# A change to a kernel

A Trainium2 kernel in Tile. Each change is traced through the code before it is run; then its result is given, and at the end why.

## The inputs

From the reference program:

~~~python
D_MODEL = 1024
BATCH = 1
SEQ = 1024
DEPTH = 1
CHUNK = 64
EPS = 1e-6
N_MOD = 6
D_HGRN = 512
D_S5 = 256
D_LRU = 256
D_MIX = D_HGRN + D_S5 + D_LRU
HGRN_HEADS = 4
HGRN_DK = D_HGRN // HGRN_HEADS
S5_GROUP = 16
S5_GROUPS = D_S5 // S5_GROUP
S5_STATE = 64
S5_DT_MIN = 0.001
S5_DT_MAX = 0.1
LRU_BLOCKS = 4
LRU_BLOCK = D_LRU // LRU_BLOCKS
CONV_W = 4
LRU_C = 8.0
PEER_HEADS = 8
N_KEYS = 128
N_EXPERTS = N_KEYS * N_KEYS
PEER_DQ = 256
PEER_TOPK = 16
PEER_BLOCK = 128
IN_COLS = 4 * D_HGRN + D_S5 + 2 * D_LRU
IN_SPLITS = (D_HGRN, 2 * D_HGRN, 3 * D_HGRN, 4 * D_HGRN, 4 * D_HGRN + D_S5, 4 * D_HGRN + D_S5 + D_LRU)
kernel_name = 'hybrid_hgrn2_s5_rglru_peer_adaln'
~~~

The reference program's inputs, by name, type and shape:

~~~text
x: float32 [1, 1024, 1024]
c: float32 [1, 1024]
w_mod: float32 [1, 1024, 6144]
b_mod: float32 [1, 6144]
g_mix: float32 [1, 1024]
w_in: float32 [1, 1024, 2816]
hgrn_lb_logits: float32 [1, 512]
s5_a_re: float32 [1, 16, 64]
s5_a_im: float32 [1, 16, 64]
s5_b_re: float32 [1, 16, 64, 16]
s5_b_im: float32 [1, 16, 64, 16]
s5_c_re: float32 [1, 16, 16, 64]
s5_c_im: float32 [1, 16, 16, 64]
s5_log_dt: float32 [1, 16]
s5_d: float32 [1, 256]
s5_w_glu: float32 [1, 256, 256]
s5_b_glu: float32 [1, 256]
lru_conv_w: float32 [1, 4, 256]
lru_conv_b: float32 [1, 256]
lru_w_a: float32 [1, 4, 64, 64]
lru_b_a: float32 [1, 256]
lru_w_x: float32 [1, 4, 64, 64]
lru_b_x: float32 [1, 256]
lru_lambda: float32 [1, 256]
g_branch: float32 [1, 1024]
w_out: float32 [1, 1024, 1024]
g_ffn: float32 [1, 1024]
peer_w_q: float32 [1, 1024, 2048]
peer_sub_keys: float32 [1, 2, 128, 128]
peer_u: float32 [1, 16384, 1024]
peer_v: float32 [1, 16384, 1024]
g_final: float32 [1024]
~~~

## The kernel

This version passes the check below.

~~~python
from contextlib import ExitStack
from itertools import chain
import math
import concourse.bass as bass
import concourse.tile as tile
from concourse import mybir
from concourse._compat import with_exitstack
from concourse.masks import make_identity
F32 = mybir.dt.float32
I32 = mybir.dt.int32
U32 = mybir.dt.uint32
U8 = mybir.dt.uint8
F32R = mybir.dt.float32r
AF = mybir.ActivationFunctionType
OP = mybir.AluOpType
AX = mybir.AxisListType
SEQ = 1024
DM = 1024
KT = DM // 128
EPS = 1e-6
BLOCKS = [1, 1, 2, 2, 2]
NTILE = SEQ // 128
DSET = [3, 4, 5]
ND = len(DSET) * 128
TBM = 256
GT = 16
GA = 8
AGB = 8
V_DVE = [5, 5, 8, 0, 0, 0, 8, 8]
PLAN = [("F", 0), ("P", 0, None), ("F", 1), ("F", 2), ("F", 3), ("F", 4), ("P", 1, 0), ("P", 2, 1), ("D",),
        ("P", 6, 2), ("P", 7, 6), ("P", None, 7), ("E",)]
NH = 4
HP = 8
TOPK = 16
NK = 128
CANDS = [(a, TOPK // (a + 1)) for a in range(TOPK)]
NCAND = sum(n for _, n in CANDS)
NEG = -3.0e38
COL_Q, COL_F, COL_I, COL_G, COL_U, COL_X, COL_Z = 0, 512, 1024, 1536, 2048, 2304, 2560
VECS = [("c", 8), ("b_mod", 48), ("g_mix", 8), ("g_branch", 8), ("g_ffn", 8), ("hgrn_lb_logits", 4),
        ("s5_d", 2), ("s5_b_glu", 2), ("lru_conv_b", 2), ("lru_b_a", 2), ("lru_b_x", 2),
        ("lru_lambda", 2), ("lru_conv_w", 8), ("s5_a_re", 8), ("s5_a_im", 8)]
@with_exitstack
def trunk(ctx, tc, x, c, w_mod, b_mod, g_mix, w_in, hgrn_lb_logits, s5_a_re, s5_a_im, s5_b_re, s5_b_im,
          s5_c_re, s5_c_im, s5_log_dt, s5_d, s5_w_glu, s5_b_glu, lru_conv_w, lru_conv_b,
          lru_w_a, lru_b_a, lru_w_x, lru_b_x, lru_lambda, g_branch, w_out, g_ffn,
          peer_w_q, peer_sub_keys, peer_u, peer_v, g_final, out):
    nc = tc.nc
    V, S, G, P_, D = nc.vector, nc.scalar, nc.gpsimd, nc.tensor, nc.sync
    src = {"c": c, "b_mod": b_mod, "g_mix": g_mix, "g_branch": g_branch, "g_ffn": g_ffn,
           "hgrn_lb_logits": hgrn_lb_logits, "s5_d": s5_d, "s5_b_glu": s5_b_glu, "lru_conv_b": lru_conv_b,
           "lru_b_a": lru_b_a, "lru_b_x": lru_b_x, "lru_lambda": lru_lambda, "lru_conv_w": lru_conv_w,
           "s5_a_re": s5_a_re, "s5_a_im": s5_a_im}
    x, w_mod, w_in, w_out, w_q = x[0], w_mod[0], w_in[0], w_out[0], peer_w_q[0]
    u_tab, v_tab, out = peer_u[0], peer_v[0], out[0]
    keep = ctx.enter_context(tc.tile_pool(name="keep", bufs=1))
    pk_ = ctx.enter_context(tc.tile_pool(name="pk", bufs=2))
    rp = ctx.enter_context(tc.tile_pool(name="rp", bufs=6))
    rctx, fctx = ExitStack(), ExitStack()
    sm = rctx.enter_context(tc.tile_pool(name="sm", bufs=2))
    ps = fctx.enter_context(tc.tile_pool(name="ps", bufs=4, space=bass.MemoryType.PSUM))
    ph = fctx.enter_context(tc.tile_pool(name="ph", bufs=2, space=bass.MemoryType.PSUM))
    pa = fctx.enter_context(tc.tile_pool(name="pa", bufs=1, space=bass.MemoryType.PSUM))
    const = fctx.enter_context(tc.tile_pool(name="const", bufs=1))
    wp = fctx.enter_context(tc.tile_pool(name="wp", bufs=3))
    xp = fctx.enter_context(tc.tile_pool(name="xp", bufs=2))
    hp_ = fctx.enter_context(tc.tile_pool(name="hp", bufs=2))
    pp = fctx.enter_context(tc.tile_pool(name="pp", bufs=1))
    t4 = fctx.enter_context(tc.tile_pool(name="t4", bufs=1))
    t2 = fctx.enter_context(tc.tile_pool(name="t2", bufs=3))
    sfp = fctx.enter_context(tc.tile_pool(name="sf", bufs=2))
    def bank():
        return ps.tile([128, 512], F32, name="bank")
    def T4():
        return t4.tile([128, 1024], F32, name="t4")
    def T2():
        return t2.tile([128, 512], F32, name="t2")
    def TS():
        return t2.tile([128, 512], F32, name="s5", bufs=5)
    def tile_n(pool, name, shape, n, **kw):
        return pool.tile([128] + shape[:-1] + [TBM], F32, name=name, **kw)[(slice(None),) * len(shape) + (slice(0, n),)]
    def mm(o, l, r, st, sp):
        P_.matmul(o, l, r, start=st, stop=sp)
    ident = keep.tile([128, 128], F32, name="ident")
    make_identity(nc, ident)
    ones = const.tile([128, 128], F32, name="ones")
    V.memset(ones, 1.0)
    epsc = keep.tile([128, 1], F32, name="epsc")
    V.memset(epsc, EPS)
    iof = keep.tile([128, 128], F32, name="iof")
    G.iota(iof, [[1, 128]], base=0, channel_multiplier=0, allow_small_or_imprecise_dtypes=True)
    rows = TS()[:, 0:128]
    V.memset(rows, 0.0)
    col = {}
    r0 = 0
    for nm, n in VECS:
        ap = src[nm]
        if nm == "lru_conv_w":
            ap = ap[0].rearrange("w (k p) -> (w k) p", p=128)
        elif nm in ("s5_a_re", "s5_a_im"):
            ap = ap[0].rearrange("(k two) s -> k (two s)", two=2)
        else:
            ap = ap.rearrange("o (k p) -> (o k) p", p=128)
        S.dma_start(out=rows[r0:r0 + n], in_=ap)
        col[nm] = r0
        r0 += n
    cols = const.tile([128, 128], F32, name="cols")
    b0 = bank()
    P_.transpose(b0[:, 0:128], rows, ident)
    V.tensor_copy(cols, b0[:, 0:128])
    def cv(nm, i=0, n=None):
        a = col[nm] + i
        return cols[:, a:a + (1 if n is None else n)]
    cond = const.tile([128, KT], F32, name="cond")
    S.activation(cond, cv("c", 0, 8), AF.Silu)
    mod = const.tile([128, 48], F32, name="mod")
    def load_w(w, c0):
        t = wp.tile([128, KT, 128], F32, name="w")
        D.dma_start(out=t, in_=w[:, c0:c0 + 128].rearrange("(k p) n -> p k n", p=128))
        return t
    def load_w2(w, k0, c0):
        t = wp.tile([128, 2, 512], F32, name="w")
        D.dma_start(out=t, in_=w[k0 * 128:(k0 + 2) * 128, c0:c0 + 512].rearrange("(k p) n -> p k n", p=128))
        return t
    def mod_rows(a):
        pm = bank()
        for k0 in range(0, KT, 2):
            w = load_w2(w_mod, k0, a * 128)
            for k in range(2):
                mm(pm, cond[:, k0 + k:k0 + k + 1].to_broadcast([128, 128]), w[:, k], k0 + k == 0, k0 + k == KT - 1)
        return pm
    def mod_cols(a):
        pm = mod_rows(a)
        for i in range(4):
            jk = TS()[:, 0:128]
            V.scalar_tensor_tensor(jk, pm[:, i * 128:i * 128 + 128], 1.0, ident, op0=OP.mult, op1=OP.mult,
                                   accum_out=mod[:, a + i:a + i + 1])
        V.tensor_tensor(mod[:, a:a + 4], mod[:, a:a + 4], cv("b_mod", a, 4), OP.add)
    for a in (0, 4, 8, 12):
        mod_cols(a)
    gmod = const.tile([128, KT], F32, name="gmod")
    V.scalar_tensor_tensor(gmod, mod[:, 8:16], 1.0, cv("g_mix", 0, 8), op0=OP.add, op1=OP.mult)
    def load_x(t):
        xt = xp.tile([128, DM], F32, name="xt")
        D.dma_start(out=xt, in_=x[t * 128:(t + 1) * 128])
        return xt
    def rstd_rows(ss, n, p=""):
        sm_ = pk_ if p else sfp
        r = sm_.tile([128, 1], F32, name=p + "rs")
        S.activation(r, ss, AF.Sqrt, bias=epsc, scale=1.0 / n)
        r2 = sm_.tile([128, 1], F32, name=p + "rs2")
        V.reciprocal(r2, r)
        return r2
    def rstd_newton(ss, n):
        nw = pk_.tile([128, 3], F32, name="nw")
        a, y, t = [nw[:, i:i + 1] for i in range(3)]
        V.tensor_scalar(a, ss, 1.0 / n, EPS, op0=OP.mult, op1=OP.add)
        V.tensor_single_scalar(t.bitcast(I32), a.bitcast(I32), 1, OP.arith_shift_right)
        V.tensor_scalar(y.bitcast(I32), t.bitcast(I32), -1.0, float(0x5F3759DF), op0=OP.mult, op1=OP.add)
        for _ in range(4):
            V.scalar_tensor_tensor(t, y, a, y, op0=OP.mult, op1=OP.mult)
            V.tensor_scalar(t, t, -0.5, 1.5, op0=OP.mult, op1=OP.add)
            V.tensor_tensor(y, y, t, OP.mult)
        return y
    def sumsq(xt, scr, p=""):
        ss = (pk_ if p else sfp).tile([128, 1], F32, name=p + "ss")
        S.activation(scr, xt, AF.Square, accum_out=ss)
        return ss
    it_ = t2.tile([128, 512], I32, name="s5", bufs=5)[:, 0:128]
    G.iota(it_, [[1, 128]], base=0, channel_multiplier=0)
    is_ = t2.tile([128, 512], I32, name="s5", bufs=5)[:, 0:128]
    G.iota(is_, [[0, 128]], base=0, channel_multiplier=1)
    xr_ = t2.tile([128, 512], I32, name="s5", bufs=5)[:, 0:128]
    V.tensor_tensor(xr_, it_, is_, OP.bitwise_xor)
    xf = TS()[:, 0:128]
    V.tensor_copy(xf, xr_)
    sf = TS()[:, 0:128]
    V.tensor_tensor(sf, it_, is_, OP.is_ge)
    xm = TS()[:, 0:128]
    V.scalar_tensor_tensor(xm, xf, 1.0, sf, op0=OP.add, op1=OP.mult)
    masks = const.tile([128, 8, 128], U8, name="masks")
    lo, hi = TS()[:, 0:128], None
    V.tensor_single_scalar(masks[:, 0], xm, 1.0, OP.is_equal)
    for m in range(7):
        b = 1 << m
        V.tensor_single_scalar(lo, xm, float(b + 1), OP.is_ge)
        V.scalar_tensor_tensor(masks[:, m + 1], xm, float(2 * b + 1), lo, op0=OP.is_lt, op1=OP.mult)
    lbt = const.tile([128, 4, 4], F32, name="lbt")
    lg = cv("hgrn_lb_logits", 0, 4)
    V.tensor_tensor(lbt[:, 0], lg, lg, OP.subtract)
    S.activation(lbt[:, 1], lbt[:, 0], AF.Exp)
    V.reciprocal(lbt[:, 2], lbt[:, 1])
    V.tensor_tensor(lbt[:, 3], lbt[:, 1], lbt[:, 2], OP.mult)
    lb = const.tile([128, 4], F32, name="lb")
    V.tensor_tensor(lb, lbt[:, 3], lbt[:, 3], OP.subtract)
    lb1 = const.tile([128, 4], F32, name="lb1")
    V.tensor_scalar(lb1, lb, -1.0, 1.0, op0=OP.mult, op1=OP.add)
    bd = const.tile([128, 4, 128], F32, name="bd")
    V.memset(bd, 0.0)
    for q in range(2):
        for e in range(2):
            S.dma_start(out=bd[64 * e:64 * e + 64, q, 64 * e:64 * e + 64], in_=lru_w_a[0, 2 * q + e])
            S.dma_start(out=bd[64 * e:64 * e + 64, 2 + q, 64 * e:64 * e + 64], in_=lru_w_x[0, 2 * q + e])
    sp = const.tile([128, 8, 2], F32, name="sp")
    lam = cv("lru_lambda", 0, 2)
    S.activation(sp[:, 0], lam, AF.Abs)
    S.activation(sp[:, 1], sp[:, 0], AF.Exp, scale=-1.0)
    V.tensor_scalar(sp[:, 2], sp[:, 1], 1.0, None, op0=OP.add)
    S.activation(sp[:, 3], sp[:, 2], AF.Ln)
    V.tensor_scalar(sp[:, 4], sp[:, 2], -1.0, 1e-30, op0=OP.add, op1=OP.max)
    V.reciprocal(sp[:, 5], sp[:, 4])
    V.tensor_tensor(sp[:, 5], sp[:, 5], sp[:, 3], OP.mult)
    V.tensor_tensor(sp[:, 5], sp[:, 5], sp[:, 1], OP.mult)
    V.tensor_single_scalar(sp[:, 6], sp[:, 2], 1.0, OP.is_equal)
    V.tensor_tensor(sp[:, 6], sp[:, 6], sp[:, 1], OP.mult)
    V.tensor_tensor(sp[:, 5], sp[:, 5], sp[:, 6], OP.add)
    V.tensor_scalar(sp[:, 7], lam, -1.0, 0.0, op0=OP.mult, op1=OP.max)
    V.tensor_tensor(sp[:, 7], sp[:, 7], sp[:, 5], OP.add)
    spp = const.tile([128, 2], F32, name="spp")
    spn = const.tile([128, 2], F32, name="spn")
    V.tensor_scalar(spp, sp[:, 7], 8.0, None, op0=OP.mult)
    V.tensor_scalar(spn, sp[:, 7], -8.0, None, op0=OP.mult)
    CW = [6.28125, 0.0019350051879882812, 3.0199159819567e-07]
    MAGIC = 12582912.0
    PI = 3.1415925
    def reduce_angle(a, n, tmp):
        V.tensor_scalar(tmp, a, 1.0 / (2.0 * math.pi), MAGIC, op0=OP.mult, op1=OP.add)
        V.tensor_scalar(tmp, tmp, MAGIC, None, op0=OP.subtract)
        for k in CW:
            V.scalar_tensor_tensor(a, tmp, -k, a, op0=OP.mult, op1=OP.add)
        V.tensor_scalar(a, a, PI, -PI, op0=OP.min, op1=OP.max)
    halfpi = const.tile([128, 1], F32, name="halfpi")
    V.memset(halfpi, math.pi / 2)
    def sincos(s_out, c_out, a, tmp):
        S.activation(s_out, a, AF.Sin)
        S.activation(tmp, a, AF.Abs)
        S.activation(c_out, tmp, AF.Sin, bias=halfpi, scale=-1.0)
    ld = const.tile([8, 2], F32, name="ld")
    S.dma_start(out=ld, in_=s5_log_dt.rearrange("o (k two) -> (o k) two", two=2))
    ldx = TS()[0:8, 0:128].rearrange("p (a b) -> p a b", a=2)
    V.tensor_copy(ldx, ld.unsqueeze(2).to_broadcast([8, 2, 64]))
    b1 = bank()
    P_.transpose(b1[:, 0:8], ldx.rearrange("k a b -> k (a b)"), ident[0:8, 0:8])
    z5 = const.tile([128, 16, 8], F32, name="z5")
    dtc, lre, lim, mag, th, sn, cs, tq, abr, abi, den, nr, zr_, zi_, ta, tb_ = [z5[:, i] for i in range(16)]
    S.activation(dtc, b1[:, 0:8], AF.Exp)
    V.tensor_single_scalar(lre, cv("s5_a_re", 0, 8), -1e-4, OP.min)
    V.tensor_copy(lim, cv("s5_a_im", 0, 8))
    V.tensor_tensor(mag, lre, dtc, OP.mult)
    S.activation(mag, mag, AF.Exp)
    V.tensor_tensor(th, lim, dtc, OP.mult)
    reduce_angle(th, 8, tq)
    sincos(sn, cs, th, tq)
    V.tensor_tensor(abr, mag, cs, OP.mult)
    V.tensor_tensor(abi, mag, sn, OP.mult)
    V.tensor_tensor(den, lre, lre, OP.mult)
    V.tensor_tensor(ta, lim, lim, OP.mult)
    V.tensor_tensor(den, den, ta, OP.add)
    V.reciprocal(den, den)
    V.tensor_scalar(nr, abr, 1.0, None, op0=OP.subtract)
    V.tensor_tensor(zr_, nr, lre, OP.mult)
    V.tensor_tensor(ta, abi, lim, OP.mult)
    V.tensor_tensor(zr_, zr_, ta, OP.add)
    V.tensor_tensor(zr_, zr_, den, OP.mult)
    V.tensor_tensor(zi_, abi, lre, OP.mult)
    V.tensor_tensor(ta, nr, lim, OP.mult)
    V.tensor_tensor(zi_, zi_, ta, OP.subtract)
    V.tensor_tensor(zi_, zi_, den, OP.mult)
    bre = TS()[:, 0:128].rearrange("p (k c) -> p k c", c=16)
    bim = TS()[:, 0:128].rearrange("p (k c) -> p k c", c=16)
    for t, a in ((bre, s5_b_re), (bim, s5_b_im)):
        S.dma_start(out=t, in_=a[0].rearrange("(k two) s c -> (two s) k c", two=2))
    bT = const.tile([128, 2, 8, 128], F32, name="bT")
    G.memset(bT, 0.0)
    zrb = zr_.unsqueeze(2).to_broadcast([128, 8, 16])
    zib = zi_.unsqueeze(2).to_broadcast([128, 8, 16])
    for ri in range(2):
        t1 = TS()[:, 0:128].rearrange("p (k c) -> p k c", c=16)
        t2_ = TS()[:, 0:128].rearrange("p (k c) -> p k c", c=16)
        V.tensor_tensor(t1, bre if ri == 0 else bim, zrb, OP.mult)
        V.tensor_tensor(t2_, bim if ri == 0 else bre, zib, OP.mult)
        bx = TS()[:, 0:256].rearrange("p (k e c) -> p k e c", e=2, c=16)
        V.memset(bx, 0.0)
        for e in range(2):
            pr = slice(64 * e, 64 * e + 64)
            V.tensor_tensor(bx[pr, :, e, :], t1[pr], t2_[pr], OP.subtract if ri == 0 else OP.add)
        bxf = bx.rearrange("p k e c -> p (k e c)")
        bb = bank()
        for q in range(2):
            P_.transpose(bb[:, q * 128:q * 128 + 128], bxf[:, q * 128:q * 128 + 128], ident)
        for k in range(8):
            pr = slice(32 * (k % 4), 32 * (k % 4) + 32)
            V.tensor_copy(bT[pr, ri, k], bb[pr, (k // 4) * 128:(k // 4) * 128 + 128])
    cT = const.tile([128, 2, 2, 128], F32, name="cT")
    for ri, a in ((0, s5_c_re), (1, s5_c_im)):
        cx = TS()[:, 0:256].rearrange("p (q e s) -> p q e s", q=2, e=2)
        V.memset(cx, 0.0)
        for g in range(16):
            S.dma_start(out=cx[16 * (g % 8):16 * (g % 8) + 16, g // 8, g % 2, :], in_=a[0, g])
        bb = bank()
        for q in range(2):
            P_.transpose(bb[:, q * 128:q * 128 + 128], cx[:, q].rearrange("p e s -> p (e s)"), ident)
        V.tensor_scalar(cT[:, ri], bb[:, 0:256].rearrange("p (q s) -> p q s", q=2),
                        1.0 if ri == 0 else -1.0, None, op0=OP.mult)
    tau = TS()[:, 0:128]
    G.iota(tau, [[1, 128]], base=1, channel_multiplier=0, allow_small_or_imprecise_dtypes=True)
    rotc = const.tile([128, 8, 128], F32, name="rotc")
    rots = const.tile([128, 8, 128], F32, name="rots")
    for half in range(2):
        angf, atf = TS(), TS()
        for k in range(4):
            kk = 4 * half + k
            V.tensor_scalar(angf[:, k * 128:k * 128 + 128], tau, th[:, kk:kk + 1], None, op0=OP.mult)
        reduce_angle(angf, 512, atf)
        kq = slice(4 * half, 4 * half + 4)
        sincos(rots[:, kq].rearrange("p k t -> p (k t)"), rotc[:, kq].rearrange("p k t -> p (k t)"), angf, atf)
    wglu = const.tile([128, 2, 256], F32, name="wglu")
    S.dma_start(out=wglu, in_=s5_w_glu[0].rearrange("(k p) n -> p k n", p=128))
    skT = const.tile([128, 2, 128], F32, name="skT")
    sk = TS()[:, 0:256].rearrange("p (a d) -> p a d", a=2)
    S.dma_start(out=sk, in_=peer_sub_keys[0].rearrange("a k d -> k a d"))
    bb = bank()
    for a in range(2):
        P_.transpose(bb[:, a * 128:a * 128 + 128], sk[:, a], ident)
    V.tensor_copy(skT, bb[:, 0:256].rearrange("p (a d) -> p a d", a=2))
    io50 = sm.tile([128, NCAND], F32, name="io50")
    G.iota(io50, [[1, NCAND]], base=0, channel_multiplier=0, allow_small_or_imprecise_dtypes=True)
    gfin = keep.tile([128, DM], F32, name="gfin")
    S.dma_start(out=gfin, in_=g_final.rearrange("(o d) -> o d", o=1).to_broadcast([128, DM]))
    state = const.tile([128, NH, 128], F32, name="state")
    V.memset(state, 0.0)
    s5s = const.tile([128, 2, 8], F32, name="s5s")
    V.memset(s5s, 0.0)
    xc_tail = const.tile([128, 2, 3], F32, name="xc_tail")
    V.memset(xc_tail, 0.0)
    lru_h = const.tile([128, 2], F32, name="lru_h")
    V.memset(lru_h, 0.0)
    bcast = {}
    x1d = tc.dram_tile([SEQ, DM], F32, name="x1d")
    h2r = tc.dram_tile([SEQ, DM], F32, name="h2r")
    h2d = tc.dram_tile([128, KT, ND], F32, name="h2d")
    gd = tc.dram_tile([ND // GT, 128, NK, GT], F32, name="gd")
    gff = const.tile([128, KT], F32, name="gff")
    def bc_row(nm, a):
        t = (keep if nm == "gt2" else const).tile([128, DM], F32, name=nm)
        for half in range(2):
            hs = slice(half * 512, half * 512 + 512)
            c0 = a * 128 + half * 512
            br = T2()
            D.dma_start(out=br, in_=b_mod[:, c0:c0 + 512].to_broadcast([128, 512]))
            V.tensor_tensor(t[:, hs], mod_rows(a + 4 * half), br, OP.add)
        bcast[nm] = t
    def late_mod():
        bc_row("gt1", 16)
        for a in (24, 28, 32, 36):
            mod_cols(a)
        V.scalar_tensor_tensor(gff, mod[:, 32:40], 1.0, cv("g_ffn", 0, 8), op0=OP.add, op1=OP.mult)
    def branch_norm(y, ks, n):
        TB = y[0].shape[-1]
        sq = [None] * len(ks)
        pb = bank()
        for i, k in enumerate(ks):
            s_ = t2.tile([128, TBM], F32, name="sq", bufs=1)[:, 0:TB]
            S.activation(s_, y[k], AF.Square)
            mm(pb[:, 0:TB], ones, s_, i == 0, i == len(ks) - 1)
        r = t2.tile([128, TBM], F32, name="rb", bufs=1)[:, 0:TB]
        S.activation(r, pb[:, 0:TB], AF.Sqrt, bias=epsc, scale=1.0 / n)
        V.reciprocal(r, r)
        for k in ks:
            V.scalar_tensor_tensor(y[k], y[k], cv("g_branch", k), r, op0=OP.mult, op1=OP.mult)
    def norm_T(xt, hT, j, sc_, sh_):
        xn = T4()
        r = rstd_rows(sumsq(xt, xn), DM)
        S.activation(xn, xt, AF.Copy, scale=r)
        for half in range(2):
            bk = bank()
            for k in range(4):
                kk = 4 * half + k
                P_.transpose(bk[:, k * 128:k * 128 + 128], xn[:, kk * 128:kk * 128 + 128], ident)
            for k in range(4):
                kk = 4 * half + k
                S.activation(hT[:, kk, j * 128:j * 128 + 128], bk[:, k * 128:k * 128 + 128], AF.Identity,
                             bias=sh_[:, kk:kk + 1], scale=sc_[:, kk:kk + 1])
    def front(t0, xts):
        NT = len(xts)
        TB = 128 * NT
        hT = tile_n(hp_, "hT", [KT, TB], TB)
        for j in range(NT):
            norm_T(xts[j], hT, j, gmod, mod[:, 0:8])
        def proj(c0):
            w = load_w(w_in, c0)
            bk = bank()
            for k in range(KT):
                mm(bk[:, 0:TB], w[:, k], hT[:, k], k == 0, k == KT - 1)
            return bk[:, 0:TB]
        f = tile_n(pp, "f", [NH, TB], TB)
        q = tile_n(pp, "q", [NH, TB], TB)
        kk_ = tile_n(pp, "kk_", [NH, TB], TB)
        v = pp.tile([128, TBM // 128, 512], F32, name="v")
        u = tile_n(pp, "u", [2, TB], TB)
        xc = pp.tile([128, 2, TBM + 3], F32, name="xc")[:, :, 0:TB + 3]
        zg = tile_n(pp, "zg", [2, TB], TB)
        for h in range(NH):
            S.activation(f[:, h], proj(COL_F + 128 * h), AF.Sigmoid)
        for h in range(NH):
            S.activation(f[:, h], f[:, h], AF.Identity, bias=lb[:, h:h + 1], scale=lb1[:, h:h + 1])
        S.activation(kk_, f, AF.Identity, bias=ones[:, 0:1], scale=-1.0)
        for h in range(NH):
            S.activation(q[:, h], proj(COL_Q + 128 * h), AF.Silu)
        vb = [bank() for _ in range(NT)]
        for k0 in range(0, KT, 2):
            w = load_w2(w_in, k0, COL_I)
            for j in range(NT):
                for k in range(2):
                    mm(vb[j], hT[:, k0 + k, j * 128:j * 128 + 128], w[:, k], k0 + k == 0, k0 + k == KT - 1)
        for j in range(NT):
            S.copy(v[:, j], vb[j])
        V.tensor_copy(xc[:, :, 0:3], xc_tail)
        for i in range(2):
            S.copy(u[:, i], proj(COL_U + 128 * i))
        for i in range(2):
            S.copy(xc[:, i, 3:], proj(COL_X + 128 * i))
        V.tensor_copy(xc_tail, xc[:, :, TB:TB + 3])
        for i in range(2):
            S.activation(zg[:, i], proj(COL_Z + 128 * i), AF.Gelu_apprx_tanh)
        E_ = G if t0 > 0 else V
        def s5_parts():
            ys = tile_n(t2, "ys", [2, TB], TB, bufs=1)
            for cc in range(NT):
                cs_ = slice(cc * 128, cc * 128 + 128)
                for qg in range(2):
                    yield
                    kq = slice(4 * qg, 4 * qg + 4)
                    wr, wi, zr, zi, t_ = [t2.tile([128, 4, 128], F32, name="s5", bufs=5) for _ in range(5)]
                    pb = [bank().rearrange("p (k t) -> p k t", k=4) for _ in range(2)]
                    for j in range(4):
                        for ri in range(2):
                            mm(pb[ri][:, j], bT[:, ri, 4 * qg + j], u[:, qg, cs_], True, True)
                    V.tensor_tensor(wr, pb[0], rotc[:, kq], OP.mult)
                    V.tensor_tensor(t_, pb[1], rots[:, kq], OP.mult)
                    V.tensor_tensor(wr, wr, t_, OP.add)
                    V.tensor_tensor(wi, pb[1], rotc[:, kq], OP.mult)
                    V.tensor_tensor(t_, pb[0], rots[:, kq], OP.mult)
                    V.tensor_tensor(wi, wi, t_, OP.subtract)
                    for k in range(4):
                        kk = 4 * qg + k
                        for ri, (zz, ww) in enumerate(((zr, wr), (zi, wi))):
                            V.tensor_tensor_scan(zz[:, k], mag[:, kk:kk + 1].to_broadcast([128, 128]), ww[:, k],
                                                 s5s[:, ri, kk:kk + 1], OP.mult, OP.add)
                    E_.tensor_tensor(wr, zr, rotc[:, kq], OP.mult)
                    E_.tensor_tensor(t_, zi, rots[:, kq], OP.mult)
                    E_.tensor_tensor(wr, wr, t_, OP.subtract)
                    E_.tensor_tensor(wi, zr, rots[:, kq], OP.mult)
                    E_.tensor_tensor(t_, zi, rotc[:, kq], OP.mult)
                    E_.tensor_tensor(wi, wi, t_, OP.add)
                    V.tensor_copy(s5s[:, 0, kq], wr[:, :, 127])
                    V.tensor_copy(s5s[:, 1, kq], wi[:, :, 127])
                    py = bank()
                    for j in range(4):
                        js = slice(32 * j, 32 * j + 32)
                        mm(py[js, 0:128], cT[:, 0, qg, js], wr[:, j], True, False)
                        mm(py[js, 0:128], cT[:, 1, qg, js], wi[:, j], False, True)
                    V.scalar_tensor_tensor(ys[:, qg, cs_], u[:, qg, cs_], cv("s5_d", qg), py[:, 0:128],
                                           op0=OP.mult, op1=OP.add)
            yield
            S.activation(ys, ys, AF.Gelu_apprx_tanh)
            for qo in range(2):
                pg = bank()
                for qi in range(2):
                    mm(pg[:, 0:TB], wglu[:, qi, qo * 128:qo * 128 + 128], ys[:, qi], qi == 0, qi == 1)
                S.activation(u[:, qo], pg[:, 0:TB], AF.Sigmoid, bias=cv("s5_b_glu", qo))
            V.tensor_tensor(u, u, ys, OP.mult)
        def lru_parts():
            xv = tile_n(t2, "lr", [2, TB], TB, bufs=4)
            ga = tile_n(t2, "lr", [2, TB], TB, bufs=4)
            gi = tile_n(t2, "lr", [2, TB], TB, bufs=4)
            aw = tile_n(t2, "lr", [2, TB], TB, bufs=4)
            for i in range(2):
                V.tensor_scalar(xv[:, i], xc[:, i, 0:TB], cv("lru_conv_w", i), cv("lru_conv_b", i),
                                op0=OP.mult, op1=OP.add)
                for w in range(1, 4):
                    V.scalar_tensor_tensor(xv[:, i], xc[:, i, w:w + TB], cv("lru_conv_w", 2 * w + i), xv[:, i],
                                           op0=OP.mult, op1=OP.add)
            yield
            for i in range(2):
                pg = bank()
                mm(pg[:, 0:TB], bd[:, i], xv[:, i], True, True)
                mm(pg[:, TB:2 * TB], bd[:, 2 + i], xv[:, i], True, True)
                S.activation(ga[:, i], pg[:, 0:TB], AF.Sigmoid, bias=cv("lru_b_a", i))
                S.activation(gi[:, i], pg[:, TB:2 * TB], AF.Sigmoid, bias=cv("lru_b_x", i))
            for i in range(2):
                S.activation(aw[:, i], ga[:, i], AF.Tanh, scale=spp[:, i:i + 1])
                S.activation(ga[:, i], ga[:, i], AF.Exp, scale=spn[:, i:i + 1])
            yield
            V.tensor_tensor(gi, gi, xv, OP.mult)
            V.tensor_scalar(xv, aw, 1.0, None, op0=OP.add)
            V.reciprocal(xv, xv)
            V.tensor_tensor(aw, aw, xv, OP.mult)
            S.activation(aw, aw, AF.Sqrt, scale=2.0)
            V.tensor_tensor(gi, gi, aw, OP.mult)
            for i in range(2):
                V.tensor_tensor_scan(xv[:, i], ga[:, i], gi[:, i], lru_h[:, i:i + 1], OP.mult, OP.add)
                V.tensor_copy(lru_h[:, i:i + 1], xv[:, i, TB - 1:TB])
            V.tensor_tensor(zg, xv, zg, OP.mult)
            yield
        yh = f
        cks = [slice(cc * 128, cc * 128 + 128) for cc in range(NT)]
        scT = []
        for cc in range(NT):
            sc_ = t2.tile([128, NH, 128], F32, name="scT", bufs=2)
            G.memset(sc_, 0.0)
            scT.append(sc_)
        def level(m):
            for cc in range(NT):
                pk = ph.tile([128, NH, 128], F32, name="pk")
                for h in range(NH):
                    mm(pk[:, h], kk_[:, h, cks[cc]], q[:, h, cks[cc]], True, True)
                V.copy_predicated(scT[cc], masks[:, m].unsqueeze(1).to_broadcast([128, NH, 128]), pk)
        parts = chain(lru_parts(), s5_parts())
        level(0)
        next(parts, None)
        V.tensor_tensor(q, q, f, OP.mult)
        pr = f
        for m in range(7):
            level(m + 1)
            next(parts, None)
            bs = 1 << m
            n = TB // (2 * bs)
            qv = q.rearrange("p h (n e b) -> p h n e b", e=2, b=bs)[:, :, :, 1]
            kv = kk_.rearrange("p h (n e b) -> p h n e b", e=2, b=bs)[:, :, :, 0]
            prv = pr.rearrange("p h (n e) -> p h n e", e=2)
            prn = sfp.tile([128, NH, TBM // (2 * bs)], F32, name=f"pr{m}", bufs=1)[:, :, 0:n]
            if bs == 1:
                qv, kv = qv[:, :, :, 0], kv[:, :, :, 0]
                V.tensor_tensor(qv, qv, prv[:, :, :, 0], OP.mult)
                V.tensor_tensor(kv, kv, prv[:, :, :, 1], OP.mult)
            else:
                V.tensor_tensor(qv, qv, prv[:, :, :, 0].unsqueeze(3).to_broadcast([128, NH, n, bs]), OP.mult)
                V.tensor_tensor(kv, kv, prv[:, :, :, 1].unsqueeze(3).to_broadcast([128, NH, n, bs]), OP.mult)
            V.tensor_tensor(prn, prv[:, :, :, 0], prv[:, :, :, 1], OP.mult)
            pr = prn
        for cc in range(NT):
            cs_ = cks[cc]
            po = bank()
            for h in range(NH):
                hs = slice(h * 128, h * 128 + 128)
                mm(po[:, hs], v[:, cc, hs], scT[cc][:, h], True, False)
                mm(po[:, hs], state[:, h], q[:, h, cs_], False, True)
            pt = bank()
            for h in range(NH):
                P_.transpose(pt[:, h * 128:h * 128 + 128], kk_[:, h, cs_], ident)
            kt = T2()
            S.copy(kt, pt)
            pst = bank()
            for h in range(NH):
                hs = slice(h * 128, h * 128 + 128)
                mm(pst[:, hs], kt[:, hs], v[:, cc, hs], True, True)
            for h in range(NH):
                V.scalar_tensor_tensor(state[:, h], state[:, h], pr[:, h, cc:cc + 1], pst[:, h * 128:h * 128 + 128],
                                       op0=OP.mult, op1=OP.add)
            sq = T2()
            S.activation(sq, po, AF.Square)
            o_ = T2()
            S.copy(o_, po)
            pn = bank()
            mm(pn, ones, sq, True, True)
            rn = T2()
            S.activation(rn, pn, AF.Sqrt, bias=epsc, scale=1.0 / 128)
            V.reciprocal(rn, rn)
            V.tensor_tensor(yh[:, :, cs_], o_.rearrange("p (h t) -> p h t", h=NH),
                            rn.rearrange("p (h t) -> p h t", h=NH), OP.mult)
        for _ in parts:
            pass
        g = tile_n(pp, "q", [NH, TB], TB)
        for h in range(NH):
            S.activation(g[:, h], proj(COL_G + 128 * h), AF.Silu)
        V.tensor_tensor(yh, yh, g, OP.mult)
        y = [yh[:, h] for h in range(NH)] + [u[:, i] for i in range(2)] + [zg[:, i] for i in range(2)]
        if t0 == 0:
            late_mod()
        branch_norm(y, [0, 1, 2, 3], 512)
        branch_norm(y, [4, 5], 256)
        branch_norm(y, [6, 7], 256)
        for half in range(2):
            po = [bank() for _ in range(NT)]
            for k0 in range(0, KT, 2):
                w = load_w2(w_out, k0, half * 512)
                for j in range(NT):
                    for k in range(2):
                        mm(po[j], y[k0 + k][:, j * 128:j * 128 + 128], w[:, k], k0 + k == 0, k0 + k == KT - 1)
            hs = slice(half * 512, half * 512 + 512)
            for j in range(NT):
                t = T2()
                V.tensor_tensor(t, po[j], bcast["gt1"][:, hs], OP.mult)
                V.tensor_tensor(xts[j][:, hs], xts[j][:, hs], t, OP.add)
        h2s = []
        h2T = tile_n(hp_, "hT", [KT, TB], TB)
        for j in range(NT):
            D.dma_start(out=x1d[(t0 + j) * 128:(t0 + j + 1) * 128], in_=xts[j])
            norm_T(xts[j], h2T, j, gff, mod[:, 24:32])
            if t0 + j in DSET:
                tk = DSET.index(t0 + j) * 128
                D.dma_start(out=h2d[:, :, tk:tk + 128], in_=h2T[:, :, j * 128:j * 128 + 128])
                h2s.append(None)
                continue
            h2 = T4()
            for half in range(2):
                bk = bank()
                for k in range(4):
                    kk = 4 * half + k
                    P_.transpose(bk[:, k * 128:k * 128 + 128], h2T[:, kk, j * 128:j * 128 + 128], ident)
                S.copy(h2[:, half * 512:half * 512 + 512], bk)
            D.dma_start(out=h2r[(t0 + j) * 128:(t0 + j + 1) * 128], in_=h2)
            h2s.append(None)
        vals = [sm.tile([128, 16, TOPK], F32, name="vals", bufs=2) for _ in range(NT)]
        inds = [sm.tile([128, 16, TOPK], U32, name="inds", bufs=2) for _ in range(NT)]
        for hpi in range(2 * HP):
            w = load_w(w_q, hpi * 128)
            bk = bank()
            for k in range(KT):
                mm(bk[:, 0:TB], w[:, k], h2T[:, k], k == 0, k == KT - 1)
            qT = t2.tile([128, TBM], F32, name="qT", bufs=2)[:, 0:TB]
            S.copy(qT, bk[:, 0:TB])
            bs = bank()
            for j in range(NT):
                mm(bs[:, j * 128:j * 128 + 128], qT[:, j * 128:j * 128 + 128], skT[:, hpi % 2], True, True)
            sc = t2.tile([128, TBM], F32, name="sc", bufs=2)[:, 0:TB]
            S.copy(sc, bs[:, 0:TB])
            for j in range(NT):
                sj = sc[:, j * 128:j * 128 + 128]
                top16(vals[j][:, hpi], inds[j][:, hpi], sj, 128)
        res = []
        for j in range(NT):
            res.append(route(vals[j], inds[j], E_))
        return h2s, res
    def top16(vo, io, s_, n):
        rest = sm.tile([128, n], F32, name=f"rest{n}")
        V.max(vo[:, 0:8], s_)
        V.max_index(io[:, 0:8], vo[:, 0:8], s_)
        V.match_replace(rest, vo[:, 0:8], s_, NEG)
        V.max(vo[:, 8:16], rest)
        V.max_index(io[:, 8:16], vo[:, 8:16], rest)
    def route(vals, inds, E_):
        vv = vals.rearrange("p (h e) k -> p h e k", e=2)
        fi = sm.tile([128, 16, TOPK], F32, name="fi", bufs=1)
        V.tensor_copy(fi, inds)
        fv = fi.rearrange("p (h e) k -> p h e k", e=2)
        V.tensor_scalar(fv[:, :, 0], fv[:, :, 0], float(NK), None, op0=OP.mult)
        cand = sm.tile([128, HP, NCAND], F32, name="cand", bufs=1)
        cidx = sm.tile([128, HP, NCAND], F32, name="cidx", bufs=1)
        o = 0
        for a, n in CANDS:
            if n > 1:
                for dst, s_ in ((cand, vv), (cidx, fv)):
                    V.tensor_tensor(dst[:, :, o:o + n], s_[:, :, 1, 0:n],
                                    s_[:, :, 0, a:a + 1].to_broadcast([128, HP, n]), OP.add)
                o += n
        m = NCAND - o
        for dst, s_ in ((cand, vv), (cidx, fv)):
            V.tensor_tensor(dst[:, :, o:], s_[:, :, 0, TOPK - m:], s_[:, :, 1, 0:1].to_broadcast([128, HP, m]), OP.add)
        best = sm.tile([128, HP, TOPK], F32, name="best", bufs=1)
        pos = sm.tile([128, HP, TOPK], U32, name="pos", bufs=1)
        for h in range(HP):
            top16(best[:, h], pos[:, h], cand[:, h], NCAND)
        pf = sm.tile([128, HP, TOPK], F32, name="pf", bufs=1)
        V.tensor_copy(pf, pos)
        ef = sm.tile([128, HP, TOPK], F32, name="ef", bufs=1)
        for h in range(HP):
            oh = sm.tile([128, TOPK, NCAND], F32, name="oh", bufs=1)
            V.tensor_tensor(oh, io50.unsqueeze(1).to_broadcast([128, TOPK, NCAND]),
                            pf[:, h].unsqueeze(2).to_broadcast([128, TOPK, NCAND]), OP.is_equal)
            E_.tensor_tensor(oh, oh, cidx[:, h].unsqueeze(1).to_broadcast([128, TOPK, NCAND]), OP.mult)
            V.tensor_reduce(ef[:, h], oh, AX.X, OP.add)
        eid = pk_.tile([128, HP * TOPK], I32, name="eid", bufs=NTILE - 1)
        V.tensor_copy(eid, ef.rearrange("p h k -> p (h k)"))
        gate = pk_.tile([128, HP, TOPK], F32, name="gate", bufs=NTILE - 1)
        V.tensor_tensor(gate, best, best[:, :, 0:1].to_broadcast([128, HP, TOPK]), OP.subtract)
        S.activation(gate, gate, AF.Exp)
        gs = sm.tile([128, HP], F32, name="gs")
        V.tensor_reduce(gs, gate, AX.X, OP.add)
        V.reciprocal(gs, gs)
        V.tensor_tensor(gate, gate, gs.unsqueeze(2).to_broadcast([128, HP, TOPK]), OP.mult)
        return eid, gate
    NS = HP * TOPK
    class Tok:
        pass
    def u_start(t, h2, eid, gate):
        o = Tok()
        o.t, o.h2, o.eid, o.gate = t, h2, eid, gate
        o.act = pk_.tile([128, NS], F32, name="act", bufs=3)
        if t not in DSET:
            o.h2 = pk_.tile([128, DM], F32, name="h2", bufs=2)
            S.dma_start(out=o.h2, in_=h2r[t * 128:(t + 1) * 128])
        return o
    def gates(j, dp, gps):
        _, _, eid, gate = toks[DSET[j]]
        ti = dp.tile([128, 2, NS], I32, name="ti", bufs=1)
        V.tensor_single_scalar(ti[:, 0], eid, 7, OP.arith_shift_right)
        V.tensor_single_scalar(ti[:, 1], eid, 127, OP.bitwise_and)
        tf = dp.tile([128, 2, NS], F32, name="tf", bufs=1)
        V.tensor_copy(tf, ti)
        bk = gps.tile([128, 4, 128], F32, name="gk")
        P_.transpose(bk[:, 0], tf[:, 0], ident)
        P_.transpose(bk[:, 1], tf[:, 1], ident)
        P_.transpose(bk[:, 2], gate.rearrange("p h k -> p (h k)"), ident)
        tT = dp.tile([128, 3, NS], F32, name="tT")
        S.copy(tT[:, 0], bk[:, 0])
        S.copy(tT[:, 1], bk[:, 1])
        S.copy(tT[:, 2], bk[:, 2])
        for c in range(128 // GT):
            stg = dp.tile([128, NK, GT], F32, name="stg")
            for q in range(GT // 4):
                pg = gps.tile([128, 4, 128], F32, name="gk")
                for i in range(4):
                    t = c * GT + q * 4 + i
                    ts = slice(t, t + 1)
                    o2 = dp.tile([128, 128], F32, name="o2", bufs=3)
                    V.tensor_scalar(o2, iof, tT[:, 1, ts], None, op0=OP.is_equal)
                    o1 = dp.tile([128, 128], F32, name="o1", bufs=3)
                    V.tensor_scalar(o1, iof, tT[:, 0, ts], tT[:, 2, ts], op0=OP.is_equal, op1=OP.mult)
                    mm(pg[:, i], o2, o1, True, True)
                S.copy(stg[:, :, q * 4:q * 4 + 4].rearrange("p a t -> p t a"), pg)
            D.dma_start(out=gd[j * (128 // GT) + c], in_=stg)
    def dense():
        fctx.close()
        rctx.close()
        dv = ctx.enter_context(tc.tile_pool(name="dv", bufs=2))
        nt = len(DSET)
        dk = ctx.enter_context(tc.tile_pool(name="dk", bufs=1))
        dp = ctx.enter_context(tc.tile_pool(name="dp", bufs=2))
        dps = ctx.enter_context(tc.tile_pool(name="dps", bufs=1, space=bass.MemoryType.PSUM))
        with tc.tile_pool(name="gps", bufs=4, space=bass.MemoryType.PSUM) as gps:
            for j in range(nt):
                gates(j, dp, gps)
        pd = ctx.enter_context(tc.tile_pool(name="pd", bufs=1, space=bass.MemoryType.PSUM))
        acc = [pd.tile([128, DM], F32, name=f"acc{j}") for j in range(nt)]
        hh = dk.tile([128, KT, ND], F32R, name="hh")
        hl = dk.tile([128, KT, ND], F32R, name="hl")
        for k in range(KT):
            hr = dp.tile([128, ND], F32, name="ag", bufs=AGB)
            D.dma_start(out=hr, in_=h2d[:, k])
            S.copy(hh[:, k], hr)
            V.tensor_tensor(hl[:, k], hr, hh[:, k].bitcast(F32), OP.subtract)
        for g in range(NK):
            rs_ = slice(g * 128, g * 128 + 128)
            un = dp.tile([128, DM], F32, name="un", bufs=3)
            D.dma_start(out=un, in_=u_tab[rs_])
            vn = dv.tile([128, DM], F32, name="vn", bufs=3)
            D.dma_start(out=vn, in_=v_tab[rs_])
            if g % GA == 0:
                gt = dp.tile([128, ND // GT, GA, GT], F32, name="gt")
                D.dma_start(out=gt, in_=gd[:, :, g:g + GA].rearrange("c p a t -> p c a t"))
            uh = dp.tile([128, KT, 128], F32R, name="uh")
            ul = dp.tile([128, KT, 128], F32R, name="ul")
            for half in range(2):
                ks = slice(4 * half, 4 * half + 4)
                bk = dps.tile([128, 4, 128], F32, name="T")
                for k in range(4):
                    kk = 4 * half + k
                    P_.transpose(bk[:, k], un[:, kk * 128:kk * 128 + 128], ident)
                S.copy(uh[:, ks], bk)
                V.tensor_tensor(ul[:, ks], bk, uh[:, ks].bitcast(F32), OP.subtract)
            pA = dps.tile([128, 512], F32, name="A")[:, 0:ND]
            for k in range(KT):
                mm(pA, uh[:, k], hh[:, k], k == 0, False)
                mm(pA, ul[:, k], hh[:, k], False, False)
                mm(pA, uh[:, k], hl[:, k], False, k == KT - 1)
            ag = dp.tile([128, ND], F32, name="ag", bufs=AGB)
            S.activation(ag, pA, AF.Gelu_apprx_tanh)
            agv = ag.rearrange("p (c t) -> p c t", t=GT)
            V.tensor_tensor(agv, agv, gt[:, :, g % GA], OP.mult)
            wh = dp.tile([128, ND], F32R, name="wh")
            S.copy(wh, ag)
            wl = dp.tile([128, ND], F32R, name="wl")
            V.tensor_tensor(wl, ag, wh.bitcast(F32), OP.subtract)
            vh = dv.tile([128, DM], F32R, name="vh")
            S.copy(vh, vn)
            vl = dv.tile([128, DM], F32R, name="vl")
            G.tensor_tensor(vl, vn, vh.bitcast(F32), OP.subtract)
            for j in range(nt):
                js = slice(j * 128, j * 128 + 128)
                for half in range(2):
                    hs = slice(half * 512, half * 512 + 512)
                    mm(acc[j][:, hs], wh[:, js], vh[:, hs], g == 0, False)
                    mm(acc[j][:, hs], wh[:, js], vl[:, hs], False, False)
                    mm(acc[j][:, hs], wl[:, js], vh[:, hs], False, g == NK - 1)
        dense.end = acc, dp, dv
    def dense_end():
        acc, dp, dv = dense.end
        for j in range(len(DSET)):
            tmp = dp.tile([128, DM], F32, name="un", bufs=3)
            V.tensor_tensor(tmp, acc[j], bcast["gt2"], OP.mult)
            finish(DSET[j], tmp, dv.tile([128, DM], F32, name="vn", bufs=3))
    def u_slot(o, k):
        ur = rp.tile([128, DM], F32, name="row")
        G.indirect_dma_start(out=ur, out_offset=None, in_=u_tab,
                             in_offset=bass.IndirectOffsetOnAxis(ap=o.eid[:, k:k + 1], axis=0))
        V.scalar_tensor_tensor(ur, ur, 1.0, o.h2, op0=OP.mult, op1=OP.mult, accum_out=o.act[:, k:k + 1])
    def v_start(o):
        o.wgt = pk_.tile([128, NS], F32, name="wgt")
        S.activation(o.wgt, o.act, AF.Gelu_apprx_tanh)
        V.tensor_tensor(o.wgt, o.wgt, o.gate.rearrange("p h k -> p (h k)"), OP.mult)
        o.acc = pa.tile([128, DM], F32, name="acc") if V_DVE[o.t] < 8 else None
        o.fin = pk_.tile([128, DM], F32, name="fin", bufs=1)
        on_dve = lambda k: k % 8 < V_DVE[o.t]
        o.dv = on_dve
        o.on_pe = [k for k in range(NS) if not on_dve(k)]
        o.on_dve = [k for k in range(NS) if on_dve(k)]
    def v_slot(o, k):
        vr = rp.tile([128, DM], F32, name="row")
        G.indirect_dma_start(out=vr, out_offset=None, in_=v_tab,
                             in_offset=bass.IndirectOffsetOnAxis(ap=o.eid[:, k:k + 1], axis=0))
        if o.dv(k):
            if k == o.on_dve[0]:
                V.tensor_scalar(o.fin, vr, o.wgt[:, k:k + 1], None, op0=OP.mult)
            else:
                V.scalar_tensor_tensor(o.fin, vr, o.wgt[:, k:k + 1], o.fin, op0=OP.mult, op1=OP.add)
            return
        dg = pk_.tile([128, 128], F32, name="dg", bufs=3)
        S.activation(dg, ident, AF.Copy, scale=o.wgt[:, k:k + 1])
        for half in range(2):
            hs = slice(half * 512, half * 512 + 512)
            mm(o.acc[:, hs], dg, vr[:, hs], k == o.on_pe[0], k == o.on_pe[-1])
    def v_end(o):
        t, tmp = o.t, o.fin
        if o.acc is not None:
            V.tensor_tensor(tmp, tmp, o.acc, OP.add)
        V.tensor_tensor(tmp, tmp, bcast["gt2"], OP.mult)
        finish(t, tmp, rp.tile([128, DM], F32, name="row"))
    def finish(t, tmp, xt):
        S.dma_start(out=xt, in_=x1d[t * 128:(t + 1) * 128])
        V.tensor_tensor(tmp, tmp, xt, OP.add)
        r = rstd_newton(sumsq(tmp, xt, "f"), DM)
        V.scalar_tensor_tensor(tmp, tmp, r, gfin, op0=OP.mult, op1=OP.mult)
        S.dma_start(out=out[t * 128:(t + 1) * 128], in_=tmp)
    blocks, t0 = [], 0
    for n in BLOCKS:
        blocks.append((t0, n))
        t0 += n
    toks = {}
    def run_front(b):
        t0, n = blocks[b]
        xts = [load_x(t0 + j) for j in range(n)]
        h2s, res = front(t0, xts)
        for j in range(n):
            toks[t0 + j] = (t0 + j, h2s[j], *res[j])
        if b == 0:
            bc_row("gt2", 40)
    def phase(tu, tv):
        o = v = None
        if tu is not None:
            o = toks[tu] = u_start(*toks[tu])
        if tv is not None:
            v = toks[tv]
            v_start(v)
        for k in range(NS):
            if o is not None:
                u_slot(o, k)
            if v is not None:
                v_slot(v, k)
        if v is not None:
            v_end(v)
    for step in PLAN:
        if step[0] == "F":
            run_front(step[1])
        elif step[0] == "D":
            dense()
        elif step[0] == "E":
            dense_end()
        else:
            phase(step[1], step[2])
_INS = ['x', 'c', 'w_mod', 'b_mod', 'g_mix', 'w_in', 'hgrn_lb_logits', 's5_a_re', 's5_a_im', 's5_b_re', 's5_b_im',
        's5_c_re', 's5_c_im', 's5_log_dt', 's5_d', 's5_w_glu', 's5_b_glu', 'lru_conv_w', 'lru_conv_b',
        'lru_w_a', 'lru_b_a', 'lru_w_x', 'lru_b_x', 'lru_lambda', 'g_branch', 'w_out', 'g_ffn',
        'peer_w_q', 'peer_sub_keys', 'peer_u', 'peer_v', 'g_final']
_OUTS = [((1, 1024, 1024), 'float32')]
def kernel(**inputs):
    import numpy as _np
    import concourse.bacc as _bacc
    import concourse.tile as _tile
    from concourse import mybir as _mybir
    from concourse.bass_utils import run_bass_kernel_spmd as _run
    nc = _bacc.Bacc("TRN2", target_bir_lowering=False, num_devices=1)
    arrays, args = {}, []
    for name in _INS:
        a = _np.ascontiguousarray(inputs[name])
        arrays[f"in_{name}_dram"] = a
        args.append(nc.dram_tensor(f"in_{name}_dram", a.shape, _mybir.dt.from_np(a.dtype), kind="ExternalInput").ap())
    for i, (shape, dtype) in enumerate(_OUTS):
        dt = _mybir.dt.from_np(_np.dtype(dtype))
        args.append(nc.dram_tensor(f"out_{i}_dram", shape, dt, kind="ExternalOutput").ap())
    with _tile.TileContext(nc, schedule_with_timeline_sim=True) as tc:
        trunk(tc, *args)
    r = _run(nc, [arrays], core_ids=[0])
    got = tuple(r.results[0][f"out_{i}_dram"] for i in range(len(_OUTS)))
    return got[0]
~~~

## The check

Each version is built for the chip and then run in the instruction-level simulator with its race detector on. The run must end, and the outputs must be finite and agree with the reference within bounds. A version can fail by a data race, a semaphore race, a deadlock, NaN or inf, wrong values, a read of memory that it has not written, or a refusal by the build. The simulator fills memory that was never written with NaN and refuses most reads of bytes that still belong to an earlier tile. Tile gives a tile its slot at its first write; tiles of one tag take their slots in the order in which the code first writes them, while other ready work may be reordered; a deadlock over slots is found when the kernel is built. The race detector takes semaphore waits and drains, with what follows from them, as order. Queue order serves between TensorE's matmuls and transposes, except in the row-tile case below; on another engine it does not order a compute instruction's write after an earlier compute instruction's read, whatever the distance. It also counts as data races, when nothing orders them, two engines on one PSUM bank and 32-partition quadrant, reads included; two matmuls from different row tiles of one tiling mode into one bank and quadrant; and two Pool instructions in which different Q7 cores both read or both write the same 16 partitions, the cores being counted from each operand's start partition. A wait on an engine's compute instruction covers its earlier compute instructions. Most reads of SBUF or PSUM bytes last written under another tensor's name are refused, padding included.

## Change 1, to the kernel above

~~~diff
--- before.py
+++ after.py
@@ -25,9 +25,11 @@
 TBM = 256
 GT = 16
 GA = 8
-AGB = 8
+AGB = 4
+RB = 5
+EB = 6
 V_DVE = [5, 5, 8, 0, 0, 0, 8, 8]
-PLAN = [("F", 0), ("P", 0, None), ("F", 1), ("F", 2), ("F", 3), ("F", 4), ("P", 1, 0), ("P", 2, 1), ("D",),
+PLAN = [("F", 0), ("P", 0, None), ("F", 1), ("F", 2), ("F", 3), ("G", 0), ("F", 4), ("G", 1), ("G", 2), ("P", 1, 0), ("P", 2, 1), ("D",),
         ("P", 6, 2), ("P", 7, 6), ("P", None, 7), ("E",)]
 NH = 4
 HP = 8
@@ -55,7 +57,7 @@
     u_tab, v_tab, out = peer_u[0], peer_v[0], out[0]
     keep = ctx.enter_context(tc.tile_pool(name="keep", bufs=1))
     pk_ = ctx.enter_context(tc.tile_pool(name="pk", bufs=2))
-    rp = ctx.enter_context(tc.tile_pool(name="rp", bufs=6))
+    rp = ctx.enter_context(tc.tile_pool(name="rp", bufs=RB))
     rctx, fctx = ExitStack(), ExitStack()
     sm = rctx.enter_context(tc.tile_pool(name="sm", bufs=2))
     ps = fctx.enter_context(tc.tile_pool(name="ps", bufs=4, space=bass.MemoryType.PSUM))
@@ -68,6 +70,7 @@
     pp = fctx.enter_context(tc.tile_pool(name="pp", bufs=1))
     t4 = fctx.enter_context(tc.tile_pool(name="t4", bufs=1))
     t2 = fctx.enter_context(tc.tile_pool(name="t2", bufs=3))
+    gp = fctx.enter_context(tc.tile_pool(name="gp", bufs=1))
     sfp = fctx.enter_context(tc.tile_pool(name="sf", bufs=2))
     def bank():
         return ps.tile([128, 512], F32, name="bank")
@@ -671,9 +674,9 @@
                             pf[:, h].unsqueeze(2).to_broadcast([128, TOPK, NCAND]), OP.is_equal)
             E_.tensor_tensor(oh, oh, cidx[:, h].unsqueeze(1).to_broadcast([128, TOPK, NCAND]), OP.mult)
             V.tensor_reduce(ef[:, h], oh, AX.X, OP.add)
-        eid = pk_.tile([128, HP * TOPK], I32, name="eid", bufs=NTILE - 1)
+        eid = pk_.tile([128, HP * TOPK], I32, name="eid", bufs=EB)
         V.tensor_copy(eid, ef.rearrange("p h k -> p (h k)"))
-        gate = pk_.tile([128, HP, TOPK], F32, name="gate", bufs=NTILE - 1)
+        gate = pk_.tile([128, HP, TOPK], F32, name="gate", bufs=EB)
         V.tensor_tensor(gate, best, best[:, :, 0:1].to_broadcast([128, HP, TOPK]), OP.subtract)
         S.activation(gate, gate, AF.Exp)
         gs = sm.tile([128, HP], F32, name="gs")
@@ -689,34 +692,35 @@
         o.t, o.h2, o.eid, o.gate = t, h2, eid, gate
         o.act = pk_.tile([128, NS], F32, name="act", bufs=3)
         if t not in DSET:
-            o.h2 = pk_.tile([128, DM], F32, name="h2", bufs=2)
+            o.h2 = pk_.tile([128, DM], F32, name="h2", bufs=1)
             S.dma_start(out=o.h2, in_=h2r[t * 128:(t + 1) * 128])
         return o
-    def gates(j, dp, gps):
+    def gates(j):
         _, _, eid, gate = toks[DSET[j]]
-        ti = dp.tile([128, 2, NS], I32, name="ti", bufs=1)
+        tw = sm.tile([128, TOPK * NCAND], F32, name="oh", bufs=1)[:, 0:4 * NS].rearrange("p (a s) -> p a s", a=4)
+        ti, tf = tw[:, 0:2].bitcast(I32), tw[:, 2:4]
         V.tensor_single_scalar(ti[:, 0], eid, 7, OP.arith_shift_right)
         V.tensor_single_scalar(ti[:, 1], eid, 127, OP.bitwise_and)
-        tf = dp.tile([128, 2, NS], F32, name="tf", bufs=1)
         V.tensor_copy(tf, ti)
-        bk = gps.tile([128, 4, 128], F32, name="gk")
+        bk = bank().rearrange("p (i t) -> p i t", i=4)
         P_.transpose(bk[:, 0], tf[:, 0], ident)
         P_.transpose(bk[:, 1], tf[:, 1], ident)
         P_.transpose(bk[:, 2], gate.rearrange("p h k -> p (h k)"), ident)
-        tT = dp.tile([128, 3, NS], F32, name="tT")
+        tT = gp.tile([128, 3, NS], F32, name="tT", bufs=1)
         S.copy(tT[:, 0], bk[:, 0])
-        S.copy(tT[:, 1], bk[:, 1])
+        S.activation(tT[:, 1], bk[:, 1], AF.Copy, scale=-1.0)
         S.copy(tT[:, 2], bk[:, 2])
         for c in range(128 // GT):
-            stg = dp.tile([128, NK, GT], F32, name="stg")
+            stg = gp.tile([128, NK, GT], F32, name="stg", bufs=1)
             for q in range(GT // 4):
-                pg = gps.tile([128, 4, 128], F32, name="gk")
+                pg = bank().rearrange("p (i t) -> p i t", i=4)
                 for i in range(4):
                     t = c * GT + q * 4 + i
                     ts = slice(t, t + 1)
-                    o2 = dp.tile([128, 128], F32, name="o2", bufs=3)
-                    V.tensor_scalar(o2, iof, tT[:, 1, ts], None, op0=OP.is_equal)
-                    o1 = dp.tile([128, 128], F32, name="o1", bufs=3)
+                    o2 = gp.tile([128, 128], F32, name="o2", bufs=2)
+                    S.activation(o2, iof, AF.Abs, bias=tT[:, 1, ts])
+                    S.activation(o2, o2, AF.Relu, bias=ones[:, 0:1], scale=-1.0)
+                    o1 = gp.tile([128, 128], F32, name="o1", bufs=2)
                     V.tensor_scalar(o1, iof, tT[:, 0, ts], tT[:, 2, ts], op0=OP.is_equal, op1=OP.mult)
                     mm(pg[:, i], o2, o1, True, True)
                 S.copy(stg[:, :, q * 4:q * 4 + 4].rearrange("p a t -> p t a"), pg)
@@ -729,9 +733,6 @@
         dk = ctx.enter_context(tc.tile_pool(name="dk", bufs=1))
         dp = ctx.enter_context(tc.tile_pool(name="dp", bufs=2))
         dps = ctx.enter_context(tc.tile_pool(name="dps", bufs=1, space=bass.MemoryType.PSUM))
-        with tc.tile_pool(name="gps", bufs=4, space=bass.MemoryType.PSUM) as gps:
-            for j in range(nt):
-                gates(j, dp, gps)
         pd = ctx.enter_context(tc.tile_pool(name="pd", bufs=1, space=bass.MemoryType.PSUM))
         acc = [pd.tile([128, DM], F32, name=f"acc{j}") for j in range(nt)]
         hh = dk.tile([128, KT, ND], F32R, name="hh")
@@ -816,7 +817,7 @@
             else:
                 V.scalar_tensor_tensor(o.fin, vr, o.wgt[:, k:k + 1], o.fin, op0=OP.mult, op1=OP.add)
             return
-        dg = pk_.tile([128, 128], F32, name="dg", bufs=3)
+        dg = pk_.tile([128, 128], F32, name="dg", bufs=2)
         S.activation(dg, ident, AF.Copy, scale=o.wgt[:, k:k + 1])
         for half in range(2):
             hs = slice(half * 512, half * 512 + 512)
@@ -865,6 +866,8 @@
             run_front(step[1])
         elif step[0] == "D":
             dense()
+        elif step[0] == "G":
+            gates(step[1])
         elif step[0] == "E":
             dense_end()
         else:
~~~

### Trace

1. The diff, hunk by hunk.
- Constants: AGB 8 to 4, RB=5, EB=6. PLAN puts `("G",0)` between F3 and F4, and G1, G2 after F4.
- `rp`: 6 to 5 slots of tag "row".
- New pool `gp` in `fctx`, between `t2` and `sfp`.
- `eid`, `gate`: 7 to 6 slots for 8 tokens.
- `h2`: 2 slots to 1.
- `gates(j)`: ti/tf become views of an "oh" tile in `sm`; "gk" PSUM becomes `bank()`; tT, stg, o1, o2 move to `gp`; tT[:,1] is negated; o2 is built on ScalarE by Abs and Relu.
- `dense`: the gps pool and its gates loop are removed.
- `dg`: 3 slots to 2. The driver gets a "G" branch.

2. Front-phase space, per partition, with 32 B rounding. keep: ident 512, epsc 32, iof 512, gfin 4096, gt2 4096 = 9248. pk: nw 64, eid 3072, gate 3072, act 1536, h2 4096, wgt 1024, fin 4096, dg 1024, fss 64 = 18048. rp 20480. sm: io50 448, vals 2048, inds 2048, rest 1024+448, fi 1024, cand and cidx 3200, best/pos/pf/ef 2048, oh 3200, gs 64 = 15552. const: 32992, of which bT 8192, rotc and rots 8192, gt1 4096, bd, cT, wglu and state 8192. wp 12288, xp 8192, hp 16384. pp: four of 4096, u and zg 4096, xc 2080 = 22560. t4 4096. t2: 6144 + 10240 + 2048 + 2048 + 8192 + 4096 + 4096 = 36864. sf: 192 + 4064 = 4256. gp: tT 1536, stg 8192, o2 1024, o1 1024 = 11776.

3. The running total is 9248, 27296, 47776, 63328, 96320, 108608, 116800, 133184, 155744, 159840, 196704, 200960, 212736. The Trainium skill's SBUF page gives 224 KiB less 16 KiB of scratch, which is 212992. The remainder is at most 256 bytes. The old total was 210688, so growth is 2048. It fits by this count, narrowly; a small reservation that is not printed would matter.

4. Dense-phase space. keep, pk and rp hold 47776; dv 28672; dk 24576; dp is ag 6144, un 12288, gt 24576, uh and ul 16384, wh and wl 6144 = 65536. The total of 166560 is well inside. PSUM: T and A take 2 banks and acc0..2 take 6, which makes 8. In the front, ps 4, ph 2 and pa 2 also make 8, and `bank()` adds none.

5. Six eid slots for eight tokens. F0 to F3 write eid 0..5 and fill the six. Can eid 6 get one? G0 precedes F4 and reads `toks[3]`; phases never name token 3, so the shift and the `bitwise_and` are its last readers and the transpose is the last reader of gate 3. Those slots go to eid 6 and gate 6.

6. eid 7 is first written in F4, and the next releases in code order come later: eid 4 in G1, eid 5 in G2, eid 0 in P(1,0). Is that a cycle? G1 needs the "oh" slot, banks, tT, stg, o1, o2, eid 4 and gate 4. In `route`, all eight oh tiles of token 7 precede `V.tensor_copy(eid, ...)` and end at the reduce into ef, so tag order does not put "oh" behind eid 7. ef(7) needs ef(6) released by the copy into eid 6, which step 5 frees. best(7) needs gate 6's subtract, freed too. F4's banks all belong to matmuls and transposes before route. tT, stg, o1 and o2 were last held by G0.

7. G1 therefore becomes ready without eid 7 or gate 7, its vector work may be placed before that copy, and it frees eid 4 and gate 4. No cycle remains; the order depends only on other ready work being movable.

8. Other cut tags. h2 with one slot: P(1,0) loads h2 for token 1 after token 0's 128 u_slots in P(0,None), and a v side never reads h2. row with 5: each iteration takes two short-lived tiles and v_end one. dg with 2: each is read by two matmuls. ag with 4: hr tiles die at the subtract. Each is a plain rotation.

9. The tw view. NCAND is 16+8+5+4+3+2+2+2+8 = 50, so oh is 800 floats, and 0:512 splits into four rows of 128. Rows 0 and 1 (int32 view) are written by the shift and the `bitwise_and`, then `V.tensor_copy(tf, ti)` fills rows 2 and 3, then the transposes read rows 2 and 3. Columns 512..799 are never read. All readers see bytes written under this tile.

10. The gate math. At token t, `tT[:, 1, ts]` is -key as a [128,1] bias. Abs gives |i - key|, and Relu with bias 1, scale -1 gives 1 at i = key and 0 at any other integer. For key 0 the bias is zero and the result is the same; for key 127 the values run 127..0. The integers are exact in fp32, so o2 equals the old is_equal mask. o1 is unchanged.

11. Operands. ScalarE reads iof (SBUF) and bk (PSUM), both legal; o2 is rewritten in place with a tracked dependency. `ones` is in const, memset at start and open until `fctx.close()` in dense, which now follows all gates. Within pg, four single start/stop matmuls fill disjoint 128-column ranges; the PSUM page says first_mm clears bits and not data, so the earlier columns survive. The copy waits for all four, and another use of the bank waits for its release.

12. gd. c runs 0..7 and j 0..2, so gd[0..23] are all written by DMA. The removed block carried the only other writer. Dense reads `gd[:, :, g:g + GA]` through the same dram tile, so the dependency on 24 stores remains. stg has one slot: chunk c+1's first copy waits for chunk c's store.

13. Pool closing: gp closes inside fctx, after sfp, in stack order. The last users of sm, gp and ps are tracked tiles, so a dense pool that takes bytes of a closed pool waits on that pool's users.

14. Weighing. No value error, unwritten read or unordered access was found. The riskiest items are the narrow margin of step 3 and the late release for eid 7 in step 6. The latter is closed by G1's independence from that copy, since "oh" is released by `V.tensor_reduce(ef[:, h], oh, AX.X, OP.add)` beforehand. The forecast is a pass, with a build refusal as the residual risk.

Verdict before the run: it passes the check (chance of passing: 80 in 100).

### Result

The version passed the check.

## Why change 1 passed

A near version deadlocked:

~~~text
DeadlockException: Deadlock detected!
Tile t4_7801 (needed by I-7803, InstActivation from kernel.py::170) is waiting for a slot of tag 't4' (without tag= or offset=, a tile's tag is its name) of pool 't4' (bufs=1); all of that tag's slots are held by t4_7775.
Tile w_7870 (needed by I-7871, InstDMACopy from kernel.py::122) is waiting for a slot of tag 'w' (without tag= or offset=, a tile's tag is its name) of pool 'wp' (bufs=3); all of that tag's slots are held by w_7834, w_7846, w_7858.
[cut]
~~~

From that version to this one:

~~~diff
--- before.py
+++ after.py
@@ -698,8 +698,8 @@
     def gates(j):
         _, _, eid, gate = toks[DSET[j]]
-        ti = sm.tile([128, TOPK * NCAND], I32, name="oh", bufs=1)[:, 0:2 * NS].rearrange("p (a s) -> p a s", a=2)
+        tw = sm.tile([128, TOPK * NCAND], F32, name="oh", bufs=1)[:, 0:4 * NS].rearrange("p (a s) -> p a s", a=4)
+        ti, tf = tw[:, 0:2].bitcast(I32), tw[:, 2:4]
         V.tensor_single_scalar(ti[:, 0], eid, 7, OP.arith_shift_right)
         V.tensor_single_scalar(ti[:, 1], eid, 127, OP.bitwise_and)
-        tf = sm.tile([128, TOPK * NCAND], F32, name="oh", bufs=1)[:, 0:2 * NS].rearrange("p (a s) -> p a s", a=2)
         V.tensor_copy(tf, ti)
         bk = bank().rearrange("p (i t) -> p i t", i=4)
~~~

The deciding rule is in the check's text: a tile gets its slot at its first write, tag order follows code order, and slot deadlocks are found at build. The fragile place is the head of `gates`. Tag "oh" in `sm` has `bufs=1`.

In the near version `ti` and `tf` were two "oh" tiles. The first write of `tf` is `V.tensor_copy(tf, ti)`, which also reads `ti`. So `tf` waits for a slot that `ti` holds, and `ti` is freed only after that copy: a cycle of one instruction. Here `ti, tf = tw[:, 0:2].bitcast(I32), tw[:, 2:4]` are disjoint rows of one tile, so one slot serves both.

The printed message does not name "oh"; part is cut. Likely its lines are the fallout: the first write of `bk = bank()...` is a transpose of `tf`, so later users of tag "bank" queue behind it. The next block's `norm_T` transposes get no bank, so `t4_7775` stays held and `t4_7801` waits; projections stall too, and `w_7834`, `w_7846`, `w_7858` stay held.

In the kernel before the change, `ti` and `tf` had tags of their own in `dp`, which protected them. The six-slot `eid`/`gate` rotation holds as well: G0 frees token 3's pair before F4, and G1, which does not need token 7's pair, can be placed ahead of that copy and free token 4's.

On a chip. No chip run of this version is shown, and a pass in the simulator leaves that open.

The trace in hindsight. The forecast was right. Step 9 decided it: it found `ti` and `tf` to be row pairs of one 512-float view within an 800-float "oh" tile. It checked bytes but did not ask what two tiles of that one-slot tag would do, which is the near version's fault.

The recount agrees on 212736 bytes against about 208 KiB, on 166560 in the dense phase, and on 8 banks in each. The pass settles step 3's doubt about an unprinted reservation and step 6's doubt about `eid` 7: the build found space and a schedule.

Step 7 leaned on the builder moving ready work ahead.

To carry over. When scratch tiles are moved onto a tag with `bufs=1`, check whether any instruction first writes one tile of that tag while reading another; such a pair can never both hold the slot, whereas two views of one tile can.
